# A change to a kernel

A Trainium2 kernel in Tile for eight cores. Each change is traced through the code before it is run; then its result is given, and at the end why.

## The inputs

From the reference program:

~~~python
D_MODEL = 1024
BATCH = 1
SEQ = 256
DEPTH = 2
GRID_W = 64
N_FOURIER_GROUPS = 4
FOURIER_GROUP_DIM = D_MODEL // 8
FOURIER_WIDTH = N_FOURIER_GROUPS * FOURIER_GROUP_DIM
CHUNK = 128
N_GATE_GROUPS = 4
GATE_GROUP_DIM = D_MODEL // 8
GATE_WIDTH = N_GATE_GROUPS * GATE_GROUP_DIM
AB_IN_WIDTH = FOURIER_WIDTH + 2 * GATE_WIDTH
AB_OUT_WIDTH = FOURIER_WIDTH + GATE_WIDTH
HEAD_DIM = 128
N_HEADS = D_MODEL // HEAD_DIM
N_KV_HEADS = 2
KV_GROUP = N_HEADS // N_KV_HEADS
QKV_WIDTH = (N_HEADS + 2 * N_KV_HEADS) * HEAD_DIM
Q_BLOCK = 128
ROPE_THETA = 10000.0
ROPE_FREQS_PER_AXIS = HEAD_DIM // 4
D_FF = ((8 * D_MODEL // 3 + 255) // 256) * 256
EPS = 1e-6
N_EVEN = (DEPTH + 1) // 2
N_ODD = DEPTH // 2
kernel_name = "hybrid_fourier_gmlp_axial_gqa_macaron_encoder"
_drawn_inputs = setup_float32
def setup_float32(seed: int = 0) -> dict:
    key = jax.random.key(0)
    ks = jax.random.split(key, 24)
    f32 = jnp.float32
    def w(k, shape, fan_in):
        return jax.random.normal(k, shape, f32) * (fan_in ** -0.5)
    def gain(k, shape):
        return 1.0 + 0.02 * jax.random.normal(k, shape, f32)
    return {
        "x": jax.random.normal(ks[0], (BATCH, SEQ, D_MODEL), f32),
        "ffn1_norm": gain(ks[1], (DEPTH, D_MODEL)),
        "ffn1_w_gate": w(ks[2], (DEPTH, D_MODEL, D_FF), D_MODEL),
        "ffn1_w_up": w(ks[3], (DEPTH, D_MODEL, D_FF), D_MODEL),
        "ffn1_w_down": w(ks[4], (DEPTH, D_FF, D_MODEL), D_FF),
        "mix_norm": gain(ks[5], (DEPTH, D_MODEL)),
        "ab_w_in": w(ks[6], (N_EVEN, D_MODEL, AB_IN_WIDTH), D_MODEL),
        "ab_v_norm": gain(ks[7], (N_EVEN, N_GATE_GROUPS, GATE_GROUP_DIM)),
        "ab_w_s": w(ks[8], (N_EVEN, N_GATE_GROUPS, CHUNK, CHUNK), CHUNK),
        "ab_b_s": gain(ks[9], (N_EVEN, N_GATE_GROUPS, CHUNK)),
        "ab_w_out": w(ks[10], (N_EVEN, AB_OUT_WIDTH, D_MODEL), AB_OUT_WIDTH),
        "attn_w_qkv": w(ks[11], (N_ODD, D_MODEL, QKV_WIDTH), D_MODEL),
        "attn_q_norm": gain(ks[12], (N_ODD, HEAD_DIM)),
        "attn_k_norm": gain(ks[13], (N_ODD, HEAD_DIM)),
        "attn_w_o": w(ks[14], (N_ODD, N_HEADS * HEAD_DIM, D_MODEL), N_HEADS * HEAD_DIM),
        "ffn2_norm": gain(ks[15], (DEPTH, D_MODEL)),
        "ffn2_w_gate": w(ks[16], (DEPTH, D_MODEL, D_FF), D_MODEL),
        "ffn2_w_up": w(ks[17], (DEPTH, D_MODEL, D_FF), D_MODEL),
        "ffn2_w_down": w(ks[18], (DEPTH, D_FF, D_MODEL), D_FF),
        "final_norm": gain(ks[19], (D_MODEL,)),
    }
def setup_float32(seed=0):
    import zlib
    import numpy as np
    out = dict(_drawn_inputs(seed))
    spreads = {}
    factors = {'ffn1_norm': 4.815,
     'mix_norm': 3.323,
     'ab_v_norm': 7.763,
     'ab_b_s': 7.877,
     'attn_q_norm': 29.54,
     'attn_k_norm': 25.717,
     'ffn2_norm': 6.114,
     'final_norm': 8.028}
    for name, (base, spread) in spreads.items():
        noise = np.random.default_rng([zlib.crc32(name.encode()), seed]).standard_normal(out[name].shape)
        drawn = base * np.exp(spread * noise) if base else spread * noise
        out[name] = __import__('jax').numpy.asarray(drawn.astype(out[name].dtype))
    for name, factor in factors.items():
        out[name] = (out[name] * factor).astype(out[name].dtype)
    return out
def setup_inputs():
    return {k: jnp.asarray(v).astype(jnp.bfloat16) for k, v in setup_float32(0).items()}
~~~

## The kernel

This version passes the check below.

~~~python
import numpy as np
import ml_dtypes
import concourse.bass as bass
import concourse.tile as tile
from concourse import mybir
ALL = ("core_a", "core_b", "hbm")
BF = mybir.dt.bfloat16
F32 = mybir.dt.float32
I32 = mybir.dt.int32
HF = mybir.dt.float16
ACT = mybir.ActivationFunctionType
ALU = mybir.AluOpType
AX = mybir.AxisListType
ENG = mybir.EngineType
P = 128
D = 1024
KT = 8
HS = 352
NS = 2
T = 256 // NS
TO = T // 8
W = KT * TO
EPS = 1e-6
PS = 1.0 / 64
RS_K, RS_S, RS_A, RS_B, RS_C = 1587601152.0, -4.41, 3.7265551576353593, 5.507511431433243, 4.880844425134606
def input_shard_spec():
    spec = {}
    for f in ("ffn1", "ffn2"):
        spec[f + "_w_gate"] = (None, None, ALL)
        spec[f + "_w_up"] = (None, None, ALL)
        spec[f + "_w_down"] = (None, ALL, None)
    spec["attn_w_o"] = (None, ALL, None)
    return spec
def _tables():
    hf, bf = np.float16, ml_dtypes.bfloat16
    ident = np.eye(P)
    d = np.arange(128)
    ang = 2 * np.pi * np.outer(d, d) / 128
    cd, sd = np.cos(ang) / np.sqrt(128), np.sin(ang) / np.sqrt(128)
    percore = np.zeros((8, P, 128))
    for r in range(8):
        h = r % 2
        percore[r] = np.concatenate([cd[:, h * 64:h * 64 + 64], sd[:, h * 64:h * 64 + 64]], 1)
    s = np.arange(256)
    angs = 2 * np.pi * np.outer(s, s) / 256
    cs, ss = np.cos(angs) / 16, -np.sin(angs) / 16
    sel = np.tile(np.eye(16), (8, 1))
    small = sel
    big = np.concatenate([cs[:128], cs[128:], ss[:128], ss[128:]], 1)
    epsr = np.zeros((P, P), np.float32)
    epsr[0] = np.float32(EPS)
    epsr[0] = epsr[0].astype(bf)
    epsr[1] = np.float32(EPS) - epsr[0]
    identb = np.concatenate([ident, epsr], 1)
    rows, cols = s // 64, s % 64
    inv = 10000.0 ** (-np.arange(32, dtype=np.float32) / 32)
    a = np.concatenate([rows[:, None] * inv[None], cols[:, None] * inv[None]], 1)
    cosr = np.repeat(np.cos(a), 2, 1)
    sinr = np.repeat(np.sin(a), 2, 1) * np.tile([-1.0, 1.0], 64)
    rope = np.concatenate([cosr[:128], cosr[128:], sinr[:128], sinr[128:]], 1)
    return small.astype(hf), big.astype(hf), percore.astype(hf), rope.astype(np.float32), identb.astype(bf)
def kernel(tc, ins, outs):
    nc = tc.nc
    small_np, big_np, percore_np, rope_np, ident_np = _tables()
    small_d = nc.inline_tensor(small_np, name="small_tab")
    big_d = nc.inline_tensor(big_np, name="big_tab")
    percore_d = nc.inline_tensor(percore_np, name="percore_tab")
    rope_d = nc.inline_tensor(rope_np, name="rope_tab")
    ident_d = nc.inline_tensor(ident_np, name="ident_tab")
    pid = nc.sync.partition_id()
    grp = pid // 2
    kv = pid // 4
    dma = nc.sync.dma_start
    adma = nc.scalar.dma_start
    with (
        tc.sbuf_pool(name="const", bufs=1) as cp,
        tc.sbuf_pool(name="wts", bufs=1) as wp,
        tc.sbuf_pool(name="act", bufs=2) as ap,
        tc.sbuf_pool(name="comm", bufs=1) as mp,
        tc.psum_pool(name="ps", bufs=1) as ps,
    ):
        rs_send = [[mp.tile([P, D], HF, name=f"rss{i}_{s}") for s in range(NS)] for i in range(2)] * 3
        rs_recv = [[mp.tile([P, D], HF, name=f"rsr{i}_{s}") for s in range(NS)] for i in range(6)]
        ag_send = [[mp.tile([P, W], HF, name=f"ags{i}_{s}") for s in range(NS)] for i in range(2)] * 3
        ag_recv = [mp.tile([P, NS, 8, KT, TO], HF, name=f"agr{i}") for i in range(5)]
        nr_send = [[mp.tile([P, TO], F32, name=f"nrs{i}_{s}") for s in range(NS)] for i in range(2)] * 3
        nr_recv = [mp.tile([P, NS, 8, TO], F32, name=f"nrr{i}") for i in range(5)]
        nc_send = [[mp.tile([TO, 1], F32, name=f"ncs{i}_{s}") for s in range(NS)] for i in range(2)]
        nc_recv = [[mp.tile([P, 1], F32, name=f"ncr{i}_{s}") for s in range(NS)] for i in range(2)]
        fin_send = [mp.tile([TO, D], HF, name=f"fs{s}") for s in range(NS)]
        fin_recv = [mp.tile([8 * TO, D], HF, name=f"fr{s}") for s in range(NS)]
        fr_send = [mp.tile([TO, 1], F32, name=f"frs{s}") for s in range(NS)]
        fr_recv = [mp.tile([8 * TO, 1], F32, name=f"frr{s}") for s in range(NS)]
        V = nc.vector
        A = nc.scalar
        warmw = cp.tile([P, 256], BF, name="warmw")
        V.memset(warmw[:], 0.0)
        nhalf = cp.tile([P, 1], F32, name="nhalf")
        nc.gpsimd.memset(nhalf[:], -0.5)
        scr = cp.tile([1, 1], F32, name="scr")
        V.memset(scr[:], 0.0)
        xt = [cp.tile([P, D], BF, name=f"xt{c}") for c in range(2)]
        identb = cp.tile([P, 2 * P], BF, name="identb")
        idb = identb[:, 0:P]
        small = cp.tile([P, 16], HF, name="small")
        sel = small[:]
        big = cp.tile([P, 1024], HF, name="big")
        rowg = cp.tile([16, P], BF, name="rowg")
        rowg2 = cp.tile([40, P], BF, name="rowg2")
        xo = cp.tile([NS * TO, D], BF, name="xo")
        dma(out=xt[0][:], in_=ins["x"][0, 0:128, :])
        adma(out=identb[:], in_=ident_d[:, :])
        adma(out=rowg[:], in_=ins["ffn1_norm"].rearrange("l (j p) -> (l j) p", p=P))
        def ffn_tiles(name, l):
            g = wp.tile([P, KT, HS], BF, name=f"{name}g{l}")
            u = wp.tile([P, KT, HS], BF, name=f"{name}u{l}")
            d = wp.tile([P, 3, D], BF, name=f"{name}d{l}")
            V.memset(d[0:32, 2, :], 0.0)
            return g, u, d
        def ffn_pieces(tiles, name, l, hd):
            g, u, d = tiles
            out = []
            for t, n in ((g, "_w_gate"), (u, "_w_up")):
                src = ins[name + n][l].rearrange("(k p) m -> p k m", p=P)
                for k in range(0, KT, 2):
                    out.append((t[:, k:k + 2, :], src[:, k:k + 2, :], 0.55))
            ds_ = ins[name + "_w_down"][l]
            for m in range(2):
                for r in range(0, 128, hd):
                    out.append((d[r:r + hd, m, :], ds_[m * 128 + r:m * 128 + r + hd, :], 0.8 * hd / 128))
            out.append((d[32:128, 2, :], ds_[256:352, :], 0.6))
            return out
        f1l0 = ffn_tiles("ffn1", 0)
        for n, (o, i, _) in enumerate(ffn_pieces(f1l0, "ffn1", 0, 128)):
            if n == 6:
                dma(out=xt[1][:], in_=ins["x"][0, 128:256, :])
            dma(out=o, in_=i)
        dma(out=small[:], in_=small_d[:, :])
        for s in range(NS):
            dma(out=xo[s * TO:(s + 1) * TO, :], in_=ins["x"][0, bass.ds(pid * TO + s * T, TO), :])
        dma(out=rowg2[0:16, :], in_=ins["mix_norm"].rearrange("l (j p) -> (l j) p", p=P))
        dma(out=rowg2[16:32, :], in_=ins["ffn2_norm"].rearrange("l (j p) -> (l j) p", p=P))
        dma(out=rowg2[32:40, :], in_=ins["final_norm"].rearrange("(j p) -> j p", p=P))
        wf = wp.tile([P, KT, 128], BF, name="wf")
        wu = wp.tile([P, KT, 128], BF, name="wu")
        wv = wp.tile([P, KT, 128], BF, name="wv")
        wout = wp.tile([P, D], BF, name="wout")
        wsr = wp.tile([P, P], BF, name="wsr")
        wsT = wp.tile([P, P], HF, name="wsT")
        dmat = wp.tile([P, 128], HF, name="dmat")
        brow = wp.tile([1, P], BF, name="brow")
        vgain = wp.tile([P, P], BF, name="vgain")
        win = ins["ab_w_in"][0].rearrange("(k p) m -> p k m", p=P)
        V.memset(wu[:, :, 0:64], 0.0)
        V.memset(vgain[:, 0:64], 1.0)
        for k in (0, 4):
            dma(out=wv[:, k:k + 4, 64:128], in_=win[:, k:k + 4, bass.ds(pid * 64 + 1024, 64)])
            dma(out=wv[:, k:k + 4, 0:64], in_=win[:, k:k + 4, bass.ds(grp * 128 + 1088 - (pid % 2) * 64, 64)])
            dma(out=wu[:, k:k + 4, 64:128], in_=win[:, k:k + 4, bass.ds(pid * 64 + 512, 64)])
        f2l0 = ffn_tiles("ffn2", 0)
        f1l1 = ffn_tiles("ffn1", 1)
        wkqv = wp.tile([P, KT, 384], BF, name="wkqv")
        wo = wp.tile([P, D], BF, name="wo")
        gqk = cp.tile([P, 2, 128], BF, name="gqk")
        gfin = cp.tile([64, 512], BF, name="gfin")
        rope = wp.tile([P, 2, NS, 128], F32, name="rope")
        wqkv = ins["attn_w_qkv"][0].rearrange("(k p) m -> p k m", p=P)
        queue = [(wf[:, k:k + 4, :], win[:, k:k + 4, bass.ds(grp * 128, 128)], 0.73) for k in (0, 4)]
        queue += [
            (wsr[:], ins["ab_w_s"][0, bass.ds(grp, 1), :, :].rearrange("o p q -> (o p) q"), 0.18),
            (dmat[:], percore_d[bass.ds(pid, 1), :, :].rearrange("o p q -> (o p) q"), 0.18),
            (brow[:], ins["ab_b_s"][0, bass.ds(grp, 1), :], 0.11),
            (vgain[:, 64:128], ins["ab_v_norm"][0].rearrange("g (h d) -> (g h) d", h=2)[bass.ds(pid, 1), :].to_broadcast([P, 64]), 0.11),
            (big[:], big_d[:, :], 0.8),
            (wout[0:64, :], ins["ab_w_out"][0, bass.ds(pid * 64, 64), :], 0.4),
            (wout[64:128, :], ins["ab_w_out"][0, bass.ds(pid * 64 + 512, 64), :], 0.4),
        ]
        queue += ffn_pieces(f2l0, "ffn2", 0, 64)
        queue.append((rope[:].rearrange("p a s b -> p (a s b)"), rope_d[:, :], 0.8))
        for z, n in enumerate(("attn_k_norm", "attn_q_norm")):
            queue.append((gqk[:, z, :], ins[n][:, :].to_broadcast([P, 128]), 0.09))
        queue += ffn_pieces(f1l1, "ffn1", 1, 64)
        for z, off in enumerate((kv * 128 + 1024, pid * 128, kv * 128 + 1280)):
            for k in range(0, KT, 4):
                queue.append((wkqv[:, k:k + 4, z * 128:z * 128 + 128], wqkv[:, k:k + 4, bass.ds(off, 128)], 0.73))
        queue += [(gfin[32 * q:32 * q + 32, :], ins["final_norm"].rearrange("(o f) -> o f", o=2)[q:q + 1, :].to_broadcast([32, 512]), 0.11) for q in range(2)]
        queue += [(wo[r:r + 64, :], ins["attn_w_o"][0][r:r + 64, :], 0.4) for r in (0, 64)]
        queue += ffn_pieces(f1l0, "ffn2", 1, 64)
        f2l1 = f1l0
        def release(us):
            while queue and us > 0:
                o, i, cost = queue.pop(0)
                first = o[0:1]
                while len(first.shape) > 2:
                    first = first[:, 0]
                if cost > 0.1:
                    nc.gpsimd.memset(first[:, 0:1], 0.0)
                dma(out=o, in_=i)
                us -= cost
        ones_d = cp.tile([P, P], BF, name="ones_d")
        nc.vector.memset(ones_d[:], 1.0 / D)
        ones_b = cp.tile([P, P], BF, name="ones_b")
        nc.vector.memset(ones_b[:], 1.0)
        ones_f = cp.tile([P, P], F32, name="ones_f")
        nc.vector.memset(ones_f[:], 1.0)
        epsm = identb[:, P:2 * P]
        mm = nc.tensor.matmul
        tr = nc.tensor.transpose
        prm = ps.tile([P, 512], F32, name="prm", tag="prm")
        pr_ = [prm[:, s * 144:s * 144 + W] for s in range(NS)]
        pm_ = [prm[:, s * 144 + W:s * 144 + W + TO] for s in range(NS)]
        def table(f):
            A.activation(scr[:], scr[:], f)
        def rsqrt(*jobs):
            ch = []
            for out, m, n, p in jobs:
                y, e, q = (ap.tile([P, n], F32, name=f"nw{z}{n}")[0:p, :] for z in "yeq")
                ch.append((out, m, y, e, q))
            for out, m, y, e, q in ch:
                V.tensor_scalar(y.bitcast(I32), m.bitcast(I32), -0.5, RS_K, ALU.mult, ALU.add)
            for out, m, y, e, q in ch:
                V.scalar_tensor_tensor(e, y, RS_S, m, ALU.mult, ALU.mult)
            for out, m, y, e, q in ch:
                V.tensor_tensor(e, e, y, ALU.mult)
            for out, m, y, e, q in ch:
                V.scalar_tensor_tensor(q, e, RS_A, e, ALU.add, ALU.mult)
            for out, m, y, e, q in ch:
                V.scalar_tensor_tensor(q, q, RS_B, e, ALU.add, ALU.mult)
            for out, m, y, e, q in ch:
                V.scalar_tensor_tensor(out, q, RS_C, y, ALU.add, ALU.mult)
        ident16 = cp.tile([P, P], HF, name="ident16")
        identf = cp.tile([P, P], F32, name="identf")
        gcol = cp.tile([P, 64], F32, name="gcol")
        h0 = cp.tile([P, KT, 256], HF, name="h0")
        rr0 = cp.tile([P, 256], F32, name="rr0")
        x = [cp.tile([P, W], F32, name=f"x{s}") for s in range(NS)]
        xh = cp.tile([P, KT, 32], HF, name="xh")
        V.memset(xh[:], 0.0)
        sel32 = cp.tile([P, 32], HF, name="sel32")
        V.memset(sel32[:], 0.0)
        fsr = cp.tile([64, 512], HF, name="fsr")
        cgs = cp.tile([P, NS, 2, 128], F32, name="cgs")
        sgs = cp.tile([P, NS, 2, 128], F32, name="sgs")
        def gain(idx):
            return gcol[:, idx * 8:(idx + 1) * 8]
        GI = {"ffn1": 0, "mix": 2, "ffn2": 4, "final": 6}
        def v3(t):
            return t.rearrange("p (j t) -> p j t", j=KT)
        nsem = NS * 18 + 11
        shared = [t[:] for l in rs_recv for t in l] + [t[:] for t in ag_recv + [nr_recv[i] for i in (1, 2, 4)] + nc_recv[0] + nc_recv[1] + fin_recv + fr_recv]
        with (
            tc.collective(replica_groups=[list(range(8))], shared_outs=shared, sems=nsem) as cc,
            tc.manual_schedule(engines={ENG.PE, ENG.Activation, ENG.DVE, ENG.Pool}),
        ):
            sems = list(cc.sems)
            def a2a(dst, src):
                sem = sems.pop()
                inc = cc.remote_dma_broadcast_einops(dst, src, remote_sem=sem, rearrange="R (S p) f -> S (R p) f")
                cc.wait_inc(sem, inc, acquire=[dst])
            def gather(dst, src, pat="R p f -> S p R f"):
                sem = sems.pop()
                inc = cc.remote_dma_broadcast_einops(dst, src, remote_sem=sem, repeat=pat)
                cc.wait_inc(sem, inc, acquire=[dst])
            def h_of(i, s, k):
                return h0[:, k, s * T:(s + 1) * T] if i is None else ag_recv[i][:, s, :, k, :]
            def r_of(i, s, n):
                r = rr0[:, s * T:(s + 1) * T] if i is None else nr_recv[i][:, s].rearrange("p r t -> p (r t)")
                return r.unsqueeze(1).to_broadcast([P, n, T])
            def proj(i, s, dst, w):
                vw = dst if i is None else dst.rearrange("p (r t) -> p r t", r=8)
                for k in range(KT):
                    mm(vw, lhsT=w(k), rhs=h_of(i, s, k), start=k == 0, stop=k == KT - 1)
            st = {}
            HALF = ((0, 1), (1, 0), (3, 1), (4, 0), (5, 1))
            HALF_AG = ((1, 0), (4, 0), (0, 1), (3, 1))
            MC = (0, 128, 224)
            REL = {(i, s): (0, 0, 0) for i in range(6) for s in range(NS)}
            REL[0, 0] = (2.0, 1.2, 0)
            REL[0, 1] = (0.9, 0, 3.2)
            REL[1, 0] = (0.5, 0.0, 3.0)
            REL[1, 1] = (0, 1.6, 0.5)
            REL[2, 0] = (1.65, 0.55, 0)
            REL[2, 1] = (1.65, 0.55, 0)
            REL[3, 0] = (1.65, 0.55, 0)
            REL[3, 1] = (0.6, 0, 9.5)
            REL[4, 1] = (0, 0, 9.0)
            def bank(tag, shape, dt=F32):
                return ps.tile([P] + shape, dt, name="b_" + tag, tag=tag)
            def warm(tag, n):
                t = bank(tag, [256])
                for _ in range(n):
                    mm(t[:], lhsT=warmw[:, 0:128], rhs=warmw[:], start=True, stop=True)
            def start_t(c):
                tp = [bank("pd0", [4, 128], BF)[:], prm[:, 0:256].bitcast(BF).rearrange("p (k t) -> p k t", k=4)]
                if c == 0:
                    gp = bank("pd2", [64], BF)
                    tr(gp[:, 0:16], rowg[:], identb[0:16, 0:16])
                    V.tensor_copy(gcol[:, 0:16], gp[:, 0:16])
                for k in range(KT):
                    tr(tp[k // 4][:, k % 4, :], xt[c][:, k * 128:(k + 1) * 128], idb)
                st["tp", c] = tp
            def start_sq(c):
                ssq = ap.tile([P, 1], F32, name="ssq")
                junk = ap.tile([P, D], HF, name="junk", bufs=1)
                A.activation(junk[:], xt[c][:], ACT.Square, accum_out=ssq[:])
                st["ssq", c] = ssq
            def start_h(c):
                cols = slice(c * 128, (c + 1) * 128)
                for b in range(2 - (c == 0)):
                    V.tensor_tensor(h0[:, 4 * b:4 * b + 4, cols], st["tp", c][b],
                                    gain(0)[:, 4 * b:4 * b + 4].unsqueeze(2).to_broadcast([P, 4, 128]), ALU.mult)
                if c == 0:
                    for k in range(4):
                        A.activation(h0[:, 4 + k, cols], st["tp", c][1][:, k, :], ACT.Copy, scale=gcol[:, 4 + k:5 + k])
            def start_n(c):
                ms = ap.tile([P, 1], F32, name="ms0")
                nc.gpsimd.tensor_scalar(ms[:], st["ssq", c][:], 1.0 / D, EPS, ALU.mult, ALU.add)
                rstd = ap.tile([P, 1], F32, name="rstd0")
                nc.gpsimd.tensor_tensor(rstd[:], ms[:], nhalf[:], ALU.pow)
                dg = ap.tile([P, P], F32, name="dg")
                nc.gpsimd.tensor_scalar(dg[:], identf[:], rstd[:], None, ALU.mult)
                st["dg", c] = dg
            def start_r(c, tag):
                rb = bank(tag, [P])
                mm(rb[:], lhsT=ones_f[:], rhs=st["dg", c][:], start=True, stop=True)
                A.copy(rr0[:, c * 128:(c + 1) * 128], rb[:])
            def ffn_first(w, gidx):
                start_sq(0)
                V.tensor_copy(identf[:], idb)
                start_t(0)
                warm("puA", 6)
                start_h(0)
                start_n(0)
                pg = [bank(t, [T]) for t in ("pgA", "pgB", "pd1")]
                pu = [bank(t, [T]) for t in ("puA", "puB", "pd2")]
                for pp, wt in ((pg, w[0]), (pu, w[1])):
                    for k in range(KT):
                        if k == 4:
                            if wt is w[0]:
                                start_r(0, "pd0")
                            else:
                                start_t(1)
                        for m in range(3):
                            mm(pp[m][:], lhsT=wt[:, k, MC[m]:MC[m] + 128], rhs=h_of(None, 0, k), start=k == 0, stop=k == KT - 1)
                r = rr0[:, 0:T]
                tg, sg, s2 = (ap.tile([P, 3, T], F32, name=n) for n in ("tg", "sg", "s2"))
                a = ap.tile([P, 3, T], HF, name="a")
                start_sq(1)
                for m in range(3):
                    V.tensor_tensor(tg[:, m, :], pg[m][:], r, ALU.mult)
                    A.activation(sg[:, m, :], tg[:, m, :], ACT.Silu)
                start_h(1)
                start_n(1)
                for m in range(3):
                    V.tensor_tensor(s2[:, m, :], sg[:, m, :], r, ALU.mult)
                for m in range(3):
                    V.scalar_tensor_tensor(a[:, m, :], pu[m][:], PS, s2[:, m, :], ALU.mult, ALU.mult)
                st["a", 0] = a
                gate(1, None, w, "A")
                start_r(1, "puA")
                down(0, 0, w)
                gate(1, None, w, "B")
                gate_act(1, None)
                late_consts()
                ffn_tail(0, 1, None, w, (lambda: reduce_x(0, 0, 0.5), lambda: reduce_h(0, 0, gidx), lambda: reduce_r(0, 0)))
                return lambda: reduce_x(0, 1, 0.5), lambda: reduce_h(0, 1, gidx), lambda: reduce_r(0, 1)
            def gate(s, hi, w, part):
                lo, n = (0, 2) if part == "A" else (2, 1)
                pg = bank("pg" + part, [n, T])
                for m in range(n):
                    c = MC[lo + m]
                    proj(hi, s, pg[:, m, :], lambda k: w[0][:, k, c:c + 128])
                st["pg", s, part] = pg
            def gate_act(s, hi):
                t = ap.tile([P, 3, T], F32, name="tg")
                sg = ap.tile([P, 3, T], F32, name="sg")
                s2 = ap.tile([P, 3, T], F32, name="s2")
                parts = (("A", 0, 2), ("B", 2, 1))
                for p, lo, n in parts:
                    V.tensor_tensor(t[:, lo:lo + n, :], st["pg", s, p][:], r_of(hi, s, n), ALU.mult)
                    A.activation(sg[:, lo:lo + n, :], t[:, lo:lo + n, :], ACT.Silu)
                for p, lo, n in parts:
                    V.tensor_tensor(s2[:, lo:lo + n, :], sg[:, lo:lo + n, :], r_of(hi, s, n), ALU.mult)
                st["s2", s] = s2
                st["a", s] = ap.tile([P, 3, T], HF, name="a")
            def up(s, hi, w, m):
                if m != 1:
                    st["pu", s, m] = bank("puA" if m == 0 else "puB", [2 - m // 2, T])
                pu = st["pu", s, 0][:, m, :] if m < 2 else st["pu", s, 2][:, 0, :]
                c = MC[m]
                proj(hi, s, pu, lambda k: w[1][:, k, c:c + 128])
            def up_act(s, m, n):
                V.scalar_tensor_tensor(st["a", s][:, m:m + n, :], st["pu", s, m][:], PS, st["s2", s][:, m:m + n, :], ALU.mult, ALU.mult)
            def send(i, s, terms, scale=None, mid=None):
                out = rs_send[i][s]
                half = (i, s) in HALF
                cuts = [(c, 256) for c in range(0, D, 256)] if half else [(0, 384), (384, 384), (768, 256)]
                tags = ("pd0", "pd1", "pd2", "pgA" if i in (1, 4) else "puA")
                pds = [bank(tags[b], [n]) for b, (c, n) in enumerate(cuts)]
                last = len(terms) - 1
                for zs in ((range(last), (last,)) if last else ((0,),)):
                    for b, (c, n) in enumerate(cuts):
                        for z in zs:
                            mm(pds[b][:], lhsT=terms[z][0], rhs=terms[z][1][:, c:c + n], start=z == 0, stop=z == last)
                for b, (c, n) in enumerate(cuts):
                    o = out[:, c:c + n]
                    if b % 2:
                        if scale is None:
                            V.tensor_copy(o, pds[b][:])
                        else:
                            V.tensor_scalar(o, pds[b][:], scale, None, ALU.mult)
                    elif scale is None:
                        A.copy(o, pds[b][:])
                    else:
                        A.activation(o, pds[b][:], ACT.Copy, scale=scale)
                    if half and b % 2:
                        c = b // 2 * 512
                        a2a(rs_recv[i][s][:, c:c + 512], out[:, c:c + 512])
                    if b == 1 and mid is not None:
                        mid()
                if i in (1, 4) and s == 1:
                    return
                if not half:
                    a2a(rs_recv[i][s][:], out[:])
                release(REL[i, s][0])
            def down(i, s, w):
                send(i, s, [(st["a", s][:, m, :], w[2][:, m, :]) for m in range(3)])
            def reduce_x(i, s, scale):
                for j in range(KT):
                    mm(pr_[s][:, j * TO:(j + 1) * TO], lhsT=rs_recv[i][s][:, j * 128:(j + 1) * 128], rhs=sel, start=True, stop=True)
                V.scalar_tensor_tensor(x[s][:], pr_[s], scale / PS, x[s][:], ALU.mult, ALU.add)
                sq = ap.tile([P, W], BF, name="sq")
                A.activation(sq[:], x[s][:], ACT.Square)
                st["sq", s] = sq
            def reduce_h(i, s, gidx):
                xg = ag_send[i][s] if i < 5 else ap.tile([P, W], HF, name="xgf")
                n = 2 if (i, s) in HALF_AG else 1
                w = KT // n
                for k in range(0, KT, w):
                    V.tensor_tensor(v3(xg[:])[:, k:k + w], v3(x[s][:])[:, k:k + w], gain(gidx)[:, k:k + w].unsqueeze(2).to_broadcast([P, w, TO]), ALU.mult)
                    if i < 5:
                        gather(ag_recv[i][:, s, :, k:k + w].rearrange("p r k t -> p r (k t)"), xg[:, k * TO:(k + w) * TO])
                if i < 5:
                    release(REL[i, s][1])
                st["xg", s] = xg
            def reduce_r(i, s, tag=None):
                sq = st["sq", s]
                if i in (0, 3):
                    pm = pm_[s][0:TO, 0:1]
                    mm(pm, lhsT=epsm[:, 0:TO], rhs=ones_b[:, 0:1], start=True, stop=False)
                    for j in range(KT):
                        mm(pm, lhsT=sq[:, j * TO:(j + 1) * TO], rhs=ones_d[:, 0:1], start=False, stop=j == KT - 1)
                    r = nc_send[i // 3][s]
                    V.tensor_copy(r[:], pm)
                    gather(nc_recv[i // 3][s][:], r[:], "R p f -> S (R p) f")
                else:
                    pm = pm_[s] if tag is None else bank(tag, [TO])[:]
                    mm(pm, lhsT=epsm, rhs=ones_b[:, 0:TO], start=True, stop=False)
                    for j in range(KT):
                        mm(pm, lhsT=ones_d[:], rhs=sq[:, j * TO:(j + 1) * TO], start=False, stop=j == KT - 1)
                    r = nr_send[i][s]
                    rsqrt((r[:], pm, TO, P))
                    gather(nr_recv[i][:, s], r[:])
                release(REL[i, s][2])
            def nop():
                pass
            def ffn_tail(i, s, hi, w, cbs):
                fx, fh, fr = cbs
                up(s, hi, w, 0)
                fx()
                if s == 1 and i in (0, 3):
                    table(ACT.Exp if i else ACT.Gelu_apprx_tanh)
                up(s, hi, w, 1)
                up_act(s, 0, 2)
                fh()
                up(s, hi, w, 2)
                up_act(s, 2, 1)
                if i < 5 or s == 0:
                    fr()
                down(i, s, w)
            def ffn(i, hi, w, gidx, prev):
                def red(s):
                    return lambda: reduce_x(i, s, 0.5), lambda: reduce_h(i, s, gidx), lambda: reduce_r(i, s)
                for s in range(NS):
                    gate(s, hi, w, "A")
                    gate(s, hi, w, "B")
                    gate_act(s, hi)
                    ffn_tail(i, s, hi, w, prev if s == 0 else red(0))
                return red(1)
            def both(i, gidx):
                reduce_x(i, 0, 1.0)
                reduce_h(i, 0, gidx)
                a2a(rs_recv[i][1][:], rs_send[i][1][:])
                release(REL[i, 1][0])
                table(ACT.Silu)
                warm("puA", 3)
                reduce_r(i, 0, tag="pd1")
                warm("puA", 5)
                def fr():
                    reduce_r(i, 1)
                    if i == 4:
                        V.tensor_scalar(xh[:, :, 0:TO], v3(x[1][:]), 2 * PS, None, ALU.mult)
                return lambda: reduce_x(i, 1, 1.0), lambda: reduce_h(i, 1, gidx), fr
            def rpow(i, s):
                rcs = ap.tile([P, 1], F32, name="rcs")
                st["rcs", s] = rcs
                nc.gpsimd.tensor_tensor(rcs[:], nc_recv[i // 3][s][:], nhalf[:], ALU.pow)
            def token_cols(i, s):
                hc = ap.tile([P, KT, T], HF, name="hc")
                for k in (0, 4):
                    V.tensor_copy(hc[:, k:k + 4, :].rearrange("p k (r t) -> p r k t", r=8), ag_recv[i][:, s, :, k:k + 4, :])
                return hc
            def fourier(i, hi, gidx, prev):
                fx, fh, fr = prev
                zf = cp.tile([P, 256], HF, name="zf")
                u = cp.tile([P, 256], HF, name="ufm")
                G = cp.tile([P, 256], HF, name="G")
                ysb, vns = [], []
                def proj_z(s):
                    pz = bank("pgB", [T])
                    proj(hi, s, pz[:], lambda k: wf[:, k, :])
                    A.copy(zf[:, s * T:(s + 1) * T], pz[:])
                def proj_v(s):
                    hc = st["hc", s]
                    pv = bank("pgA", [T])
                    for k in range(KT):
                        mm(pv[:], lhsT=hc[:, k, :], rhs=wv[:, k, :], start=k == 0, stop=k == KT - 1)
                    st["pv", s] = pv
                def proj_u(s):
                    pu = bank("pgB", [T])
                    for k in range(KT):
                        mm(pu[:], lhsT=st["hc", s][:, k, :], rhs=wu[:, k, :], start=k == 0, stop=k == KT - 1)
                    st["pu", s] = pu
                def act_v(s):
                    v = ap.tile([P, 128], F32, name="vgel")
                    A.activation(v[:], st["pv", s][:], ACT.Gelu_apprx_tanh, scale=st["rcs", s][:])
                    ssv = ap.tile([P, 1], F32, name="ssv")
                    jv = ap.tile([P, 128], BF, name="jv")
                    A.activation(jv[:], v[:], ACT.Square, accum_out=ssv[:])
                    st["v", s] = (v, ssv)
                def norm_v(s):
                    v, ssv = st["v", s]
                    vr = ap.tile([P, 1], F32, name="vr")
                    nc.gpsimd.tensor_scalar(vr[:], ssv[:], 1.0 / 128, EPS, ALU.mult, ALU.add)
                    nc.gpsimd.tensor_tensor(vr[:], vr[:], nhalf[:], ALU.pow)
                    st["vr", s] = vr
                def part_n(s):
                    vn = ap.tile([P, 128], HF, name="vn")
                    V.scalar_tensor_tensor(vn[:], st["v", s][0][:], st["vr", s][:], vgain[:], ALU.mult, ALU.mult)
                    vns.append(vn)
                def act_u(s):
                    ut = ap.tile([P, 128], HF, name="ut")
                    A.activation(ut[:], st["pu", s][:], ACT.Gelu_apprx_tanh, scale=st["rcs", s][:])
                    st["ut", s] = ut
                def turn_u(s):
                    p = prm[:, 320:384].bitcast(HF) if s else bank("pd2", [128], HF)[:]
                    tr(p, st["ut", s][:], ident16[:])
                    V.tensor_copy(u[:, s * T:(s + 1) * T], p)
                def part_y(s):
                    py = bank("pd1", [128])
                    mm(py[:], lhsT=zf[:, s * T:(s + 1) * T], rhs=dmat[:], start=True, stop=True)
                    y = ap.tile([P, 128], HF, name="y")
                    V.tensor_scalar(y[:], py[:], st["rcs", s][:], None, ALU.mult)
                    ysb.append(y)
                def part3(s):
                    cols = slice(s * T, (s + 1) * T)
                    psx = bank("puB", [128])
                    mm(psx[:], lhsT=ones_b[0:1, :], rhs=brow[:], start=True, stop=False)
                    mm(psx[:], lhsT=vns[s][:], rhs=wsT[:], start=False, stop=True)
                    V.scalar_tensor_tensor(G[64:128, cols], psx[64:128, :], PS, u[64:128, cols], ALU.mult, ALU.mult)
                st["hc", 0] = token_cols(hi, 0)
                rpow(hi, 0)
                proj_z(0)
                proj_v(0)
                act_v(0)
                fourier_consts()
                fx()
                proj_u(0)
                fh()
                part_y(0)
                warm("puA", 2)
                fr()
                act_u(0)
                norm_v(0)
                turn_u(0)
                pf = bank("pd0", [256])
                def part_f(c):
                    mm(pf[0:64, :], lhsT=ysb[c][:, 0:64], rhs=big[:, c * 256:c * 256 + 256], start=c == 0, stop=False)
                    mm(pf[0:64, :], lhsT=ysb[c][:, 64:128], rhs=big[:, 512 + c * 256:768 + c * 256], start=False, stop=c == 1)
                part_f(0)
                st["hc", 1] = token_cols(hi, 1)
                part_n(0)
                rpow(hi, 1)
                proj_z(1)
                proj_v(1)
                part_y(1)
                part3(0)
                act_v(1)
                part_f(1)
                proj_u(1)
                V.tensor_scalar(G[0:64, :], pf[0:64, :], PS, None, ALU.mult)
                norm_v(1)
                act_u(1)
                part_n(1)
                send(i, 0, [(G[:, 0:T], wout[:])], mid=lambda: turn_u(1))
                warm("puA", 1)
                part3(1)
                warm("puA", 1)
                send(i, 1, [(G[:, T:2 * T], wout[:])])
                return both(i, gidx)
            def attention(i, hi, gidx, prev):
                fx, fh, fr = prev
                kT = cp.tile([P, 256], HF, name="kT")
                qT = cp.tile([P, 256], HF, name="qT")
                vsb, rqs = [], []
                sc = 128 ** -0.5
                def part_v(s):
                    pv = bank("puB", [128])
                    proj(hi, s, pv[:], lambda k: wkqv[:, k, 256:384])
                    vT = ap.tile([P, 128], HF, name="vT")
                    A.copy(vT[:], pv[:])
                    st["vT", s] = vT
                    st["ss", s] = ap.tile([P, 2], F32, name="ss")
                def part_kq(s, z):
                    pp = bank(("pgA", "pgB")[z], [128])
                    for k in range(KT):
                        mm(pp[:], lhsT=st["hc", s][:, k, :], rhs=wkqv[:, k, z * 128:z * 128 + 128], start=k == 0, stop=k == KT - 1)
                    f = ap.tile([P, 128], F32, name=f"kq{z}") if s == 0 else pp
                    if s == 0:
                        A.copy(f[:], pp[:])
                    j = ap.tile([P, 128], BF, name="jkq")
                    A.activation(j[:], f[:], ACT.Square, accum_out=st["ss", s][:, z:z + 1])
                    st["kq", s, z] = f
                def rope_of(s, zs):
                    for z in zs:
                        f = st["kq", s, z]
                        t1 = ap.tile([P, 128], F32, name="t1")
                        t2 = ap.tile([P, 128], F32, name="t2")
                        o = ap.tile([P, 128], (F32, HF)[z], name=f"ro{z}")
                        fv, tv, gv = (t.rearrange("p (f two) -> p f two", two=2) for t in (f[:], t2[:], sgs[:, s, z, :]))
                        V.tensor_tensor(t1[:], f[:], cgs[:, s, z, :], ALU.mult)
                        for b in range(2):
                            V.tensor_tensor(tv[:, :, b], fv[:, :, 1 - b], gv[:, :, b], ALU.mult)
                        V.tensor_tensor(o[:], t1[:], t2[:], ALU.add)
                        st["ro", s, z] = o
                def epsn(s):
                    ee = ap.tile([P, 1], F32, name="ee")
                    nc.gpsimd.tensor_scalar(ee[:], nc_recv[hi // 3][s][:], EPS, None, ALU.mult)
                    rpow(hi, s)
                    st["ee", s] = ee
                def tok_v(s):
                    pv = bank("puA", [128], HF)
                    tr(pv[:], st["vT", s][:], ident16[:])
                    v = ap.tile([P, 128], HF, name="v")
                    A.activation(v[:], pv[:], ACT.Copy, scale=st["rcs", s][:])
                    vsb.append(v)
                def norm(s, z):
                    r = ap.tile([P, 1], F32, name=f"rkq{z}")
                    nc.gpsimd.tensor_scalar(r[:], st["ss", s][:, z:z + 1], 1.0 / 128, st["ee", s][:], ALU.mult, ALU.add)
                    nc.gpsimd.tensor_tensor(r[:], r[:], nhalf[:], ALU.pow)
                    if z == 0:
                        k16 = ap.tile([P, 128], HF, name="k16")
                        A.activation(k16[:], st["ro", s, 0][:], ACT.Copy, scale=r[:])
                        st["ro", s, 0] = k16
                    else:
                        rq = ap.tile([P, 1], F32, name="rq")
                        nc.gpsimd.tensor_scalar(rq[:], r[:], sc, None, ALU.mult)
                        rqs.append(rq)
                def norm2(s):
                    r = ap.tile([P, 2], F32, name="rkq2")
                    nc.gpsimd.tensor_scalar(r[:], st["ss", s][:], 1.0 / 128, st["ee", s][:], ALU.mult, ALU.add)
                    nc.gpsimd.tensor_tensor(r[:], r[:], nhalf[:].to_broadcast([P, 2]), ALU.pow)
                    k16 = ap.tile([P, 128], HF, name="k16")
                    A.activation(k16[:], st["ro", s, 0][:], ACT.Copy, scale=r[:, 0:1])
                    st["ro", s, 0] = k16
                    rq = ap.tile([P, 1], F32, name="rq")
                    nc.gpsimd.tensor_scalar(rq[:], r[:, 1:2], sc, None, ALU.mult)
                    rqs.append(rq)
                def turn(s, z):
                    p = bank(("pd2", "pd1")[z], [128], HF)
                    tr(p[:], st["ro", s, z][:], ident16[:])
                    o = (kT, qT)[z][:, s * T:(s + 1) * T]
                    if (s, z) == (0, 1):
                        A.copy(o, p[:])
                    else:
                        V.tensor_copy(o, p[:])
                st["hc", 0] = token_cols(hi, 0)
                epsn(0)
                part_v(0)
                part_kq(0, 0)
                part_kq(0, 1)
                fx()
                fh()
                rope_of(0, (0,))
                warm("pd0", 2)
                norm2(0)
                fr()
                tok_v(0)
                epsn(1)
                st["hc", 1] = token_cols(hi, 1)
                rope_of(0, (1,))
                warm("pd0", 4)
                part_v(1)
                part_kq(1, 0)
                part_kq(1, 1)
                rope_of(1, (0,))
                turn(0, 0)
                turn(0, 1)
                norm(1, 0)
                norm(1, 1)
                rope_of(1, (1,))
                warm("pd0", 7)
                turn(1, 0)
                turn(1, 1)
                release(7.0)
                oT = cp.tile([P, 256], HF, name="oT")
                psc, es_, e_, ptss = [], [], [], []
                for c in range(2):
                    p = bank(("pgA", "pgB")[c], [256])
                    mm(p[:], lhsT=qT[:, c * 128:(c + 1) * 128], rhs=kT[:], start=True, stop=True)
                    psc.append(p)
                tok_v(1)
                for c in range(2):
                    rq = rqs[c]
                    mx = ap.tile([P, 1], F32, name="mx")
                    V.tensor_reduce(mx[:], psc[c][:], AX.X, ALU.max)
                    V.scalar_tensor_tensor(mx[:], mx[:], -1.0, rq[:], ALU.mult, ALU.mult)
                    e = ap.tile([P, 256], HF, name="e")
                    es = ap.tile([P, 1], F32, name="es")
                    A.activation(e[:], psc[c][:], ACT.Exp, bias=mx[:], scale=rq[:], accum_out=es[:])
                    e_.append(e)
                    es_.append(es)
                warm("pd0", 7)
                def turn_e(c):
                    pt = bank(("puA", "puB")[c], [256], HF)
                    for z in range(2):
                        tr(pt[:, z * 128:(z + 1) * 128], e_[c][:, z * 128:(z + 1) * 128], ident16[:])
                    pts = ap.tile([P, 256], HF, name="pts")
                    if c == 0:
                        V.tensor_copy(pts[:], pt[:])
                    else:
                        A.copy(pts[:], pt[:])
                    ptss.append(pts)
                def pv_of(c):
                    po = bank(("pgA", "pgB")[c], [128])
                    for z in range(2):
                        mm(po[:], lhsT=vsb[z][:], rhs=ptss[c][:, z * 128:(z + 1) * 128], start=z == 0, stop=z == 1)
                    V.tensor_scalar(oT[:, c * 128:(c + 1) * 128], po[:], PS, None, ALU.mult)
                turn_e(0)
                V.reciprocal(es_[0][:], es_[0][:])
                pv_of(0)
                turn_e(1)
                V.reciprocal(es_[1][:], es_[1][:])
                warm("pd0", 1)
                send(i, 0, [(oT[:, 0:T], wo[:])], scale=es_[0][:])
                pv_of(1)
                send(i, 1, [(oT[:, T:2 * T], wo[:])], scale=es_[1][:])
                return both(i, gidx)
            def late_consts():
                V.tensor_copy(ident16[:], idb)
                V.tensor_copy(sel32[:, 0:16], sel)
                gp = bank("pd1", [64], BF)
                tr(gp[:, 0:40], rowg2[:], identb[0:40, 0:40])
                V.tensor_copy(gcol[:, 16:56], gp[:, 0:40])
                xp = bank("pd2", [KT, NS * TO], BF)
                for k in range(KT):
                    tr(xp[:, k, :], xo[:, k * 128:(k + 1) * 128], identb[0:NS * TO, 0:NS * TO])
                for s in range(NS):
                    V.tensor_copy(v3(x[s][:]), xp[:, :, s * TO:(s + 1) * TO])
            def fourier_consts():
                wsp = bank("puA", [P], BF)
                tr(wsp[:], wsr[:], idb)
                V.tensor_copy(wsT[:], wsp[:])
            def attn_consts():
                for z in range(2):
                    g = gqk[:, z, :].unsqueeze(1).to_broadcast([P, NS, 128])
                    gv = gqk[:, z, :].rearrange("p (f two) -> p f two", two=2)
                    nc.gpsimd.tensor_tensor(cgs[:, :, z, :], rope[:, 0], g, ALU.mult)
                    for b in range(2):
                        o, i = (t.rearrange("p s (f two) -> p s f two", two=2)[:, :, :, b] for t in (sgs[:, :, z, :], rope[:, 1]))
                        nc.gpsimd.tensor_tensor(o, i, gv[:, :, 1 - b].unsqueeze(1).to_broadcast([P, NS, 64]), ALU.mult)
            table(ACT.Silu)
            warm("puA", 14)
            prev = ffn_first(f1l0, GI["mix"])
            prev = fourier(1, 0, GI["ffn2"], prev)
            prev = ffn(2, 1, f2l0, GI["ffn1"] + 1, prev)
            attn_consts()
            prev = ffn(3, 2, f1l1, GI["mix"] + 1, prev)
            prev = attention(4, 3, GI["ffn2"] + 1, prev)
            ffn(5, 4, f2l1, GI["final"], prev)
            yo = [cp.tile([P, D], BF, name=f"yo{s}") for s in range(NS)]
            def final_r(s):
                pm = bank(("pd0", "pd1")[s], [1])
                mm(pm[0:TO, :], lhsT=epsm[:, 0:TO], rhs=ones_b[:, 0:1], start=True, stop=False)
                for j in range(KT):
                    mm(pm[0:TO, :], lhsT=st["sq", s][:, j * TO:(j + 1) * TO], rhs=ones_d[:, 0:1], start=False, stop=j == KT - 1)
                m = ap.tile([TO, 1], F32, name="mfin")
                A.copy(m[:], pm[0:TO, :])
                nc.gpsimd.tensor_tensor(fr_send[s][:], m[:], nhalf[0:TO, :], ALU.pow)
            def scale_out(s, c, n, eng):
                o, i = yo[s][:, c:c + n], fin_recv[s][:, c:c + n]
                if eng is V:
                    V.tensor_scalar(o, i, fr_recv[s][:], None, ALU.mult)
                else:
                    A.activation(o, i, ACT.Copy, scale=fr_recv[s][:])
                (dma if eng is V else adma)(out=outs[0][0, s * T:(s + 1) * T, c:c + n], in_=o)
            pat = "R p f -> S (R p) f"
            prow = bank("puB", [512])
            for q in range(2):
                mm(prow[32 * q:32 * q + 32, :], lhsT=warmw[:, 0:32], rhs=wo[:, 0:512], start=True, stop=False)
            for j in range(KT):
                q, c = j // 4, j % 4 * 128
                mm(prow[32 * q:32 * q + 32, c:c + 128], lhsT=xh[:, j, :], rhs=ident16[:], start=False, stop=False)
            py = [bank(t, [512], HF) for t in ("pgA", "pgB")]
            for j in range(KT):
                c = j % 4 * 128
                tr(py[j // 4][0:TO, c:c + 128], st["xg", 0][:, j * TO:(j + 1) * TO], ident16[:])
            V.tensor_copy(fin_send[0][:, 0:512], py[0][0:TO, :])
            A.copy(fin_send[0][:, 512:1024], py[1][0:TO, :])
            gather(fin_recv[0][:], fin_send[0][:], pat)
            final_r(0)
            gather(fr_recv[0][:], fr_send[0][:], pat)
            warm("pd2", 4)
            reduce_x(5, 1, 0.5)
            for q in range(2):
                mm(prow[32 * q:32 * q + 32, :], lhsT=sel32[:], rhs=rs_recv[5][1][:, q * 512:(q + 1) * 512], start=False, stop=True)
            final_r(1)
            V.scalar_tensor_tensor(fsr[:], prow[0:64, :], 0.5 / PS, gfin[:], ALU.mult, ALU.mult)
            for q in range(2):
                gather(fin_recv[1][:, q * 512:(q + 1) * 512], fsr[32 * q:32 * q + TO, :], pat)
            gather(fr_recv[1][:], fr_send[1][:], pat)
            scale_out(0, 0, 768, V)
            scale_out(0, 768, 256, A)
            scale_out(1, 0, 640, V)
            scale_out(1, 640, 384, A)
~~~

## The check

Each version is built for the chip and then run in the instruction-level simulator with its race detector on. The run must end, and the outputs must be finite and agree with the reference within bounds. A version can fail by a data race, a semaphore race, a deadlock, NaN or inf, wrong values, a read of memory that it has not written, or a refusal by the build. The simulator fills memory that was never written with NaN and refuses most reads of bytes that still belong to an earlier tile. Tile gives a tile its slot at its first write; tiles of one tag take their slots in the order in which the code first writes them, while other ready work may be reordered; a deadlock over slots is found when the kernel is built.

## Change 1, to the kernel above

~~~diff
--- before.py
+++ after.py
@@ -175,17 +175,17 @@
             (wout[0:64, :], ins["ab_w_out"][0, bass.ds(pid * 64, 64), :], 0.4),
             (wout[64:128, :], ins["ab_w_out"][0, bass.ds(pid * 64 + 512, 64), :], 0.4),
         ]
-        queue += ffn_pieces(f2l0, "ffn2", 0, 64)
+        queue += ffn_pieces(f2l0, "ffn2", 0, 128)
         queue.append((rope[:].rearrange("p a s b -> p (a s b)"), rope_d[:, :], 0.8))
         for z, n in enumerate(("attn_k_norm", "attn_q_norm")):
             queue.append((gqk[:, z, :], ins[n][:, :].to_broadcast([P, 128]), 0.09))
-        queue += ffn_pieces(f1l1, "ffn1", 1, 64)
-        for z, off in enumerate((kv * 128 + 1024, pid * 128, kv * 128 + 1280)):
+        queue += ffn_pieces(f1l1, "ffn1", 1, 128)
+        for z, off in ((2, kv * 128 + 1280), (0, kv * 128 + 1024), (1, pid * 128)):
             for k in range(0, KT, 4):
                 queue.append((wkqv[:, k:k + 4, z * 128:z * 128 + 128], wqkv[:, k:k + 4, bass.ds(off, 128)], 0.73))
         queue += [(gfin[32 * q:32 * q + 32, :], ins["final_norm"].rearrange("(o f) -> o f", o=2)[q:q + 1, :].to_broadcast([32, 512]), 0.11) for q in range(2)]
         queue += [(wo[r:r + 64, :], ins["attn_w_o"][0][r:r + 64, :], 0.4) for r in (0, 64)]
-        queue += ffn_pieces(f1l0, "ffn2", 1, 64)
+        queue += ffn_pieces(f1l0, "ffn2", 1, 128)
         f2l1 = f1l0
         def release(us):
             while queue and us > 0:
@@ -277,12 +277,12 @@
             REL = {(i, s): (0, 0, 0) for i in range(6) for s in range(NS)}
             REL[0, 0] = (2.0, 1.2, 0)
             REL[0, 1] = (0.9, 0, 3.2)
-            REL[1, 0] = (0.5, 0.0, 3.0)
-            REL[1, 1] = (0, 1.6, 0.5)
-            REL[2, 0] = (1.65, 0.55, 0)
-            REL[2, 1] = (1.65, 0.55, 0)
-            REL[3, 0] = (1.65, 0.55, 0)
-            REL[3, 1] = (0.6, 0, 9.5)
+            REL[1, 0] = (0.5, 0.0, 2.0)
+            REL[1, 1] = (0, 2.2, 0)
+            REL[2, 0] = (1.7, 0.55, 0)
+            REL[2, 1] = (1.7, 0.55, 0)
+            REL[3, 0] = (1.7, 0.55, 0.5)
+            REL[3, 1] = (0.5, 0, 3.0)
             REL[4, 1] = (0, 0, 9.0)
             def bank(tag, shape, dt=F32):
                 return ps.tile([P] + shape, dt, name="b_" + tag, tag=tag)
~~~

### Trace

1. The diff, hunk by hunk.
   - `ffn_pieces(f2l0, "ffn2", 0, 128)`: the down weight `d` of f2l0 arrives in one piece of 128 rows per m, not two of 64.
   - `ffn_pieces(f1l1, "ffn1", 1, 128)`: the same for f1l1.
   - The `wkqv` loop is now an explicit list `(2, kv*128+1280), (0, kv*128+1024), (1, pid*128)`: queue order v, k, q.
   - `ffn_pieces(f1l0, "ffn2", 1, 128)`: the same piece size for the reused f1l0 tiles.
   - The `REL` table: (1,0), (1,1), all of 2, and (3,0), (3,1) change, which moves the positions at which `release` emits memsets on Pool and loads on the sync queue.
   - No PSUM tag, collective or shape of a tile is touched.

2. Piece geometry. With hd=128, `for r in range(0, 128, hd)` gives r=0 only, so the pieces are `d[0:128, 0, :]` from rows 0:128 and `d[0:128, 1, :]` from rows 128:256, at cost 0.8 each. The third piece `d[32:128, 2, :]` takes rows 256:352, 96 rows, unchanged. Rows 0:32 of m=2 come from `V.memset(d[0:32, 2, :], 0.0)` in `ffn_tiles`. Does the reuse of f1l0 lose those zeros? No piece writes d[0:32, 2], so they stay. `MC = (0, 128, 224)` with a zeroed overlap of 32 rows still matches. One set costs 8×0.55+1.6+0.6 = 6.6, as it did with hd=64.

3. Column mapping of `wkqv`. Old enumeration: z=0 is kv*128+1024 (k), z=1 is pid*128 (q), z=2 is kv*128+1280 (v). The new pairs carry the same z with the same offset. `part_v` reads columns 256:384 and `part_kq` reads z*128, so the contents agree. The destinations are disjoint, so their order among themselves is free.

4. Main question: is each load emitted before the first line that reads it? A load emitted later would leave the reader on unwritten bytes, or in the reused f1l0 tiles on the old weights. `release(us)` pops while us > 0. First part, unchanged values:
   - `send(0,0)`, 2.0: wf, wf, wsr, dmat, brow, vgain (ends at −0.04).
   - `reduce_h(0,0)`, 1.2: big, wout low half; 1.2−0.8−0.4 ends at or just below zero in floating point. Were it just above, one more item would simply come early.
   - `send(0,1)`, 0.9: wout high half, g0 of f2l0 (−0.05).
   - `reduce_r(0,1)`, 3.2: g1, g2, g3, u0, u1, u2 (−0.10).
   Everything fourier reads (wf, wsr, dmat, brow, vgain, big, wout) precedes its reader.

5. Layer step 1, new values. `send(1,0)`, 0.5: u3. `send(1,1)` returns before its release. In `both(1)`: `reduce_h(1,0)` releases 0.0, `release(REL[1,1][0])` is 0, and `reduce_r(1,0)` releases 2.0: d0 (1.2), d1 (0.4), d2 (−0.2). Was 2.0 in place of 3.0 too little for f2l0? The set is complete here, and `ffn(2, ...)` starts afterwards. Closed with three costs counted.

6. Step 2. In `ffn_tail(2,0)`, `fh` is `reduce_h(1,1)`, 2.2: rope (1.4), gqk (1.31), gqk (1.22), f1l1 g0 (0.67), g1 (0.12), g2 (−0.43). `fr` releases 0. `down(2,0)`, 1.7: g3 (1.15), u0 (0.6), u1 (0.05), u2 (−0.5). `reduce_h(2,0)`, 0.55: u3, exactly 0, stops. `down(2,1)`, 1.7: d0 (0.9), d1 (0.1), d2 (−0.5). Thus f1l1 is whole before `ffn(3, ...)`. `attn_consts()` stands between and reads rope and gqk, both emitted in `ffn_tail(2,0)`.

7. Is that last release sensitive to rounding? 1.7−0.8−0.8 is about 0.1, far from zero, so d2 pops at any rounding. Likewise 1.7−3×0.55 is about 0.05, so u2 pops. At `reduce_h(2,0)` 0.55−0.55 is exact. If u2 had been missed, u3 and d2 would be at risk; they are not.

8. Step 3. `reduce_h(2,1)`, 0.55: v0. `down(3,0)`, 1.7: v1 (0.97), k0 (0.24), k1 (−0.49). `reduce_h(3,0)`, 0.55: q0. `reduce_r(3,0)`, 0.5: q1 (−0.23). `down(3,1)`, 0.5: gfin (0.39), gfin (0.28), wo[0:64] (−0.12). All six `wkqv` pieces are out before `attention`, whose first readers are `part_v(0)` and `part_kq(0, ·)`. The new 0.5 in `REL[3, 0]` emits q1; even without it, `down(3,1)` would.

9. Step 4. In attention `reduce_h(3,1)` releases 0. `fr` is `reduce_r(3,1)`, 3.0: wo[64:128] (2.6), then the ffn2 l=1 g0 (2.05), g1 (1.5), g2 (0.95), g3 (0.4), u0 (−0.15). `wo` is read first at `send(4, 0, ...)`, later. `release(7.0)`: u1, u2, u3, d0, d1, d2 cost 3.85, and the queue is empty. `ffn(5, ..., f2l1, ...)` follows. `gfin` is read at the very end.

10. Overwriting f1l0: does a new load hit a tile still being read? Its old readers are `ffn_first` gates, ups and `down(0,·)`, emitted three layers earlier. The `f1l0` loads are first emitted in attention, so the dependencies are reader-then-writer, tracked on the tile, and Tile makes the waits. No remote write targets these tiles.

11. Pool neighbours. Each item with cost over 0.1 emits `nc.gpsimd.memset(first[:, 0:1], 0.0)` on SBUF, legal for Pool. For `d[0:128, m, :]` `first` is partition 0; for `wkqv` the 3-D `first` is reduced by `first[:, 0]`. Could a moved memset block Pool in a cycle? Before `rpow`, `norm2` and `final_r` the moved memsets never wait on a later instruction. The load then overwrites the memset element (write after write, ordered). Fewer memsets for `d` now stand in the queue.

12. DMA shape and semaphores. A 128-row destination splits over 16 engines by the Trainium skill's page on DMA: Bandwidth & Descriptors, and needs 8 data rows per engine, far below its descriptor limit. The `sems.pop()` calls are untouched, so their number against `NS * 18 + 11` = 47 does not move. The moved loads use Tile's own waits. No space changes.

13. Weighing. The riskiest new accesses are the read of f1l1's `d[:, 2]` after the release of 1.7 in `down(2,1)`, and `wkqv` q read in `part_kq(0,1)`. The first closes on d2 emitted with 0.1 left, the second on `REL[3, 0]`'s 0.5 emitting q1 before attention. Every weight is emitted ahead of its reader with identical contents, so a pass is forecast.

Verdict before the run: it passes the check (chance of passing: 95 in 100).

### Result

The version passed the check.

## Why change 1 passed

A near version read memory that it had not written, or went out of bounds:

~~~text
concourse.bass_interp.WorkerFailure: Worker process crashed during simulation: 2 (exit code 1), 3 (exit code 1), 4 (exit code 1), 5 (exit code 1), 6 (exit code 1), 7 (exit code 1), 8 (exit code 1)
Worker 2 raised RuntimeError: Attempt to read data for sbuf tensor wkqv_225 (id: 82) accessed memory that's uninitialized
(The other workers' errors are in this exception's `raised`, and on stderr.)
~~~

From that version to this one:

~~~diff
--- before.py
+++ after.py
@@ -181,5 +181,5 @@
             queue.append((gqk[:, z, :], ins[n][:, :].to_broadcast([P, 128]), 0.09))
         queue += ffn_pieces(f1l1, "ffn1", 1, 128)
-        for z, off in enumerate((kv * 128 + 1024, pid * 128, kv * 128 + 1280)):
+        for z, off in ((2, kv * 128 + 1280), (0, kv * 128 + 1024), (1, pid * 128)):
             for k in range(0, KT, 4):
                 queue.append((wkqv[:, k:k + 4, z * 128:z * 128 + 128], wqkv[:, k:k + 4, bass.ds(off, 128)], 0.73))
@@ -279,9 +279,10 @@
             REL[0, 1] = (0.9, 0, 3.2)
             REL[1, 0] = (0.5, 0.0, 2.0)
-            REL[1, 1] = (0, 1.6, 0.5)
-            REL[2, 0] = (1.65, 0.55, 0)
-            REL[2, 1] = (1.65, 0.55, 0)
-            REL[3, 0] = (1.65, 0.55, 0)
-            REL[3, 1] = (0.6, 0, 3.0)
+            REL[1, 1] = (0, 2.2, 0)
+            REL[2, 0] = (1.7, 0.55, 0)
+            REL[2, 1] = (1.7, 0.55, 0)
+            REL[3, 0] = (1.7, 0.55, 0.5)
+            REL[3, 1] = (0.5, 0, 3.0)
+            REL[4, 1] = (0, 0, 9.0)
             def bank(tag, shape, dt=F32):
                 return ps.tile([P] + shape, dt, name="b_" + tag, tag=tag)
~~~

The rule is in the code: `release` pops loads in queue order `while queue and us > 0`, so a tile is written only once the running budgets reach it.

The narrow place is `wkqv`, first read by `part_v(0)` and `part_kq(0, ...)`, before `fh` or `fr` can release more in attention.

In the near version `down(2,1)` ends on d1. `reduce_h(2,1)` (0.55) then emits d2, `down(3,0)` (1.65) emits k0, k1, q0, `reduce_h(3,0)` emits q1, and `down(3,1)` (0.6) emits only v0. The second v half is missing when `part_v(0)` reads `wkqv[:, k, 256:384]` for k from 4. That fits the message "sbuf tensor wkqv_225 ... uninitialized"; the slice is likely, as the message names only the tensor.

Here `REL[1, 1] = (0, 2.2, 0)` and the 1.7 entries complete f1l1 in `down(2,1)`. Then v0; v1, k0, k1; q0; and q1 through the 0.5 of `REL[3, 0]`. All six pieces precede attention.

By count, the budgets decide it. The old k, q, v order with the new budgets would also finish in time, while the new order with the near version's budgets would leave q1 out (both not run).

On a chip. No chip run of this version is shown, and a pass in the simulator leaves that open.

The trace in hindsight. The forecast was right. Steps 6 and 8 decided it, and their counts hold on recount.

Step 7 is false: "If u2 had been missed, u3 and d2 would be at risk". Then `reduce_h(2,0)` emits u2, `down(2,1)` emits u3, d0, d1, and `reduce_h(2,1)` emits d2 before `down(3,0)` reads it; `wkqv` still completes, with q1 in `down(3,1)`.

Step 10 is false: "emitted three layers earlier". The last f1l0 readers are in stage 0 and the new loads start in stage 4, four stages later.

Step 13 ranks the f1l1 `d` read beside q, though the near run failed on `wkqv`. The pass settles the load-before-read doubts in the simulator.

To carry over. When a change retunes budgets or order of a queue that issues weight loads between compute stages, replay the pops with the real costs up to each tile's first reader. Check that every piece is out, the last piece in queue order above all.
